# A change to a kernel

A Trainium2 kernel in raw Bass for eight cores. Each change is traced through the code before it is run; then its result is given, and at the end why.

## The inputs

From the reference program:

~~~python
D_MODEL = 1024
BATCH = 1
SEQ = 2048
DEPTH = 1
CHUNK = 64
Q_BLOCK = 128
CONV_WIDTH = 31
D_CONV = D_MODEL // 2
N_HEADS = 4
HEAD_DIM = 64
V_DIM = 2 * HEAD_DIM
D_ATTN = N_HEADS * V_DIM
D_QK = N_HEADS * 2 * HEAD_DIM
N_BRANCH = 2
EPS = 1e-6
IN_GROUPS = (2 * D_CONV, D_CONV, D_QK, D_QK, D_ATTN, D_ATTN, N_BRANCH * D_MODEL)
D_IN = 2 * D_CONV + D_CONV + 2 * D_QK + 2 * D_ATTN + N_BRANCH * D_MODEL
kernel_name = "hybrid_conformer_conv_diff_attn_gated_block"
_drawn_inputs = setup_inputs
def setup_inputs(seed: int = 0) -> dict:
    key = jax.random.key(seed)
    ks = jax.random.split(key, 17)
    n = jax.random.normal
    L = DEPTH
    return {
        "x": n(ks[0], (BATCH, SEQ, D_MODEL), jnp.float32),
        "w_in": n(ks[1], (L, D_MODEL, D_IN), jnp.float32) * D_MODEL ** -0.5,
        "conv_w": n(ks[2], (L, CONV_WIDTH, D_CONV), jnp.float32) * CONV_WIDTH ** -0.5,
        "conv_b": n(ks[3], (L, D_CONV), jnp.float32) * 0.01,
        "conv_ln_g": 1.0 + 0.05 * n(ks[4], (L, D_CONV), jnp.float32),
        "conv_ln_b": 0.01 * n(ks[5], (L, D_CONV), jnp.float32),
        "w_conv_proj": n(ks[6], (L, D_CONV, D_MODEL), jnp.float32) * D_CONV ** -0.5,
        "lambda_q1": 0.1 * n(ks[7], (L, HEAD_DIM), jnp.float32),
        "lambda_k1": 0.1 * n(ks[8], (L, HEAD_DIM), jnp.float32),
        "lambda_q2": 0.1 * n(ks[9], (L, HEAD_DIM), jnp.float32),
        "lambda_k2": 0.1 * n(ks[10], (L, HEAD_DIM), jnp.float32),
        "subln_g": 1.0 + 0.05 * n(ks[11], (L, V_DIM), jnp.float32),
        "w_attn_proj": n(ks[12], (L, D_ATTN, D_MODEL), jnp.float32) * D_ATTN ** -0.5,
        "w_out": n(ks[13], (L, D_MODEL, D_MODEL), jnp.float32) * D_MODEL ** -0.5,
        "norm_pre_g": 1.0 + 0.05 * n(ks[14], (L, D_MODEL), jnp.float32),
        "norm_post_g": 1.0 + 0.05 * n(ks[15], (L, D_MODEL), jnp.float32),
    }
def setup_inputs(seed=0):
    import zlib
    import numpy as np
    out = dict(_drawn_inputs(seed))
    spreads = {}
    factors = {'conv_b': 7.372,
     'conv_ln_b': 8.0,
     'lambda_k1': 21.696,
     'lambda_q2': 21.562,
     'lambda_k2': 40.224,
     'lambda_q1': 8.0}
    for name, (base, spread) in spreads.items():
        noise = np.random.default_rng([zlib.crc32(name.encode()), seed]).standard_normal(out[name].shape)
        drawn = base * np.exp(spread * noise) if base else spread * noise
        out[name] = __import__('jax').numpy.asarray(drawn.astype(out[name].dtype))
    for name, factor in factors.items():
        out[name] = (out[name] * factor).astype(out[name].dtype)
    return out
~~~

## The kernel

This version passes the check below. Parts that the changes do not touch are left out, as marked.

~~~python
import numpy as np
import concourse.bass as bass
from concourse import mybir
F32 = mybir.dt.float32
F32R = mybir.dt.float32r
ALU = mybir.AluOpType
ACT = mybir.ActivationFunctionType
CORES = 8
P = 128
SEQ = 2048
D_MODEL = 1024
D_CONV = 512
N_HEADS = 4
HEAD_DIM = 64
MAPS = 2
CHUNK = 64
TAPS = 31
PAD = TAPS - 1
EPS = 1e-6
LAMBDA_INIT = 0.8 - 0.6
MASKED = -1e30
BANK = 512
BANKS = 8
KD = D_MODEL // P
CT = D_CONV // P
TILES = SEQ // P
OWN = 2
SEG = P + PAD
OWN_T = OWN * SEG
HALO_TILES = -(-OWN_T // P)
HALO_ROWS = -(-OWN_T // HALO_TILES)
STEPS = OWN * N_HEADS
Q_SCALE = HEAD_DIM ** -0.5
A_IN, B_IN, KEY, VALUE, Z_CONV, QUERY, Z_ATTN, GATE0, GATE1, GATE2, GATE3, CONV_OUT = range(12)
GROUPS = 12
CHUNKS = 4
CHUNK_COLS = 1024
LATE_CHUNKS = 4 + KD
GROUP_COLUMN = {A_IN: 0, B_IN: 512, Z_CONV: 1024, QUERY: 1536, KEY: 2048, VALUE: 2560, Z_ATTN: 3072,
                GATE0: 3584, GATE1: 4096, GATE2: 4608, GATE3: 5120}
STREAM = (A_IN, Z_CONV, QUERY, Z_ATTN, GATE0, GATE1, GATE2, GATE3, CONV_OUT)
RING = 5
EARLY_ROWS = 8
GROUP = 4
ROW_TILES = GROUP
KEY_GROUPS = SEQ // P // GROUP
X_SLOTS = 6
SLOT = {0: 4, 1: 5, 2: 4, 3: 5, 4: 0, 5: 1, 6: 2, 7: 3, 10: 4, 11: 5, 8: 0, 9: 1, 14: 2, 15: 3, 12: 0, 13: 1}
LOAD_ORDER = tuple(SLOT)
def before_in_slot(t):
    earlier = [u for u in LOAD_ORDER[:LOAD_ORDER.index(t)] if SLOT[u] == SLOT[t]]
    return earlier[-1] if earlier else None
def turn_in_slot(t):
    return len([u for u in LOAD_ORDER[:LOAD_ORDER.index(t) + 1] if SLOT[u] == SLOT[t]])
SMALL = CT * (TAPS + 3) + 2
def slope(head):
    return 2.0 ** (-8.0 * (head + 1) / N_HEADS)
STEP_ORDER = ((0, 0), (0, 1), (1, 0), (1, 1), (0, 2), (0, 3), (1, 2), (1, 3))
def step_tile(s):
    return STEP_ORDER[s][0]
def step_head(s):
    return STEP_ORDER[s][1]
def last_step(tile):
    return max(s for s in range(STEPS) if step_tile(s) == tile)
def key_blocks(s):
    return (step_tile(s) + 1) * SEQ // OWN // BANK
PAIR = 2
def pieces(s):
    return [(b, m) for b in range(key_blocks(s) // PAIR) for m in range(MAPS)]
FRONT = {2: 2, 3: 2, 4: 2, 5: 1, 6: 2, 7: 2}
TURNED = 2
COPIES_BETWEEN = (4, 5)
SEAM = TILES - 2
def map_parts(s):
    return sum(key_blocks(before) // PAIR for before in range(s + 1))
def scores_of(s):
    return [("s", s, *piece) for piece in pieces(s)] if s < STEPS else []
FIRST = [(("a", 0), 0), (("a", 1), 1), (("a", 2), 2), (("a", 3), 3), (("ssq",), 7), (("b", 0), 4), (("b", 1), 5),
         (("rstd",), 7), (("b", 2), 6), (("b", 3), 7)]
def middle_jobs():
    def tokens(t):
        return [("k", t), ("v", t), ("k_t", t)]
    def own(kind):
        return [(kind, i) for i in range(OWN)]
    def by_columns(g, heads=range(N_HEADS)):
        return [("kt", g, h) for h in heads]
    def values_of(g):
        return [("v", t) for t in range(GROUP * g, min(GROUP * (g + 1), SEAM))]
    jobs = [("zc", c) for c in range(CT)] + tokens(0) + own("q")
    jobs += tokens(1) + own("za") + own("g0") + own("g1") + own("g2") + own("g3")
    jobs += tokens(2) + [("r_t", 1)] + tokens(3) + own("conv_t") + by_columns(1, (0, 1)) + own("conv_back") + by_columns(1, (2, 3))
    jobs += [("yc", i, half) for i in range(OWN) for half in range(2)] + values_of(1)
    jobs += [("r_t", 2)] + by_columns(2) + values_of(2) + [("r_t", 3)] + by_columns(3) + values_of(3)
    return jobs
def last_jobs():
    jobs = [("q_t", 0), ("q_t", 1)]
    for s in range(2):
        jobs += scores_of(s) + [("q_t", s + 2), ("v", SEAM + s)]
    for s in range(2, STEPS):
        mine = scores_of(s)
        turns = [("p_t", s - 2, g) for g in range(key_blocks(s - 2))]
        jobs += mine[:FRONT[s]] + turns[:TURNED] + mine[FRONT[s]:] + turns[TURNED:]
        if s + 2 < STEPS:
            jobs.append(("q_t", s + 2))
        jobs.append(("pv", s - 2))
    last = STEPS - 1
    jobs += [("p_t", last - 1, g) for g in range(key_blocks(last - 1))] + [("o_t", 0), ("pv", last - 1)]
    jobs += [("ya", 0, 0), ("ya", 0, 1)] + [("p_t", last, g) for g in range(key_blocks(last))]
    jobs += [("m_t", 0, 0), ("m_t", 0, 1), ("pv", last), ("out", 0, 0), ("o_t", 1), ("ya", 1, 0), ("ya", 1, 1)]
    jobs += [("m_t", 1, 0), ("m_t", 1, 1), ("out", 0, 1), ("out", 1, 0), ("out", 1, 1)]
    return jobs
BANKS_OF = {"v": (6, 7), "q_t": (4, 5), "s": (0, 2), "p_t": (4, 5),
            "pv": (6, 7), "o_t": (4, 5), "ya": (0, 1), "m_t": (4, 5), "out": (2, 3, 6, 7)}
def place_jobs():
    used, turns, places = [0] * BANKS, {}, {}
    for job, b in FIRST:
        used[b] += 1
        places[job] = (b, used[b])
    for n, job in enumerate(middle_jobs()):
        b = n % BANKS
        used[b] += 1
        places[job] = (b, used[b])
    seam = list(used)
    for job in last_jobs():
        choice = BANKS_OF[job[0]]
        if job[:2] == ("p_t", STEPS - 1) and job[2] >= TURNED:
            choice = (2, 3)
# ... lines 128 to 133 left out
PLACE, USED_BEFORE_SEAM = place_jobs()
LAST_JOB = {A_IN: ("a", 3), B_IN: ("b", 3), Z_CONV: ("zc", 3), QUERY: ("q", 1), Z_ATTN: ("za", 1),
            GATE0: ("g0", 1), GATE1: ("g1", 1), GATE2: ("g2", 1), GATE3: ("g3", 1)}
def stream_at(group, j):
    return STREAM.index(group) * CHUNKS + j
def ring_slot(n):
    last = CHUNKS * STREAM.index(CONV_OUT)
    return n % RING if n < last else (n - last + 2) % (RING - 1)
def ring_before(n):
    earlier = [m for m in range(n) if ring_slot(m) == ring_slot(n)]
    return earlier[-1] if earlier else None
def ring_turn(n):
    return len([m for m in range(n + 1) if ring_slot(m) == ring_slot(n)])
LATE_BY_STEP = {4: 1, 5: 2, 6: 3}
LATE_IN_STEP = {2: (1,), 3: (2, 3), 4: (4,), 5: (5,), 7: (6, 7), 8: (8, 9), 9: (10, 11)}
DISTANCE_STEPS = 4 * SEQ // BANK
class Memory:
    def __init__(self, nc):
        self.nc = nc
        self.base = (nc.sbuf_base + 63) // 64 * 64
    def at(self, name, offset, shape, dtype=F32):
        return self.nc.alloc_sbuf_tensor_at(name, shape, dtype, offset=self.base + offset)
KB = 1024
def build(nc, dram):
    from contextlib import ExitStack
    with ExitStack() as ctx:
        program(nc, ctx, dram)
def program(nc, ctx, dram):
    mem = Memory(nc)
    place = [0]
    def fixed(name, shape, dtype=F32):
        size = int(np.prod(shape[1:])) * 4
        tensor = mem.at(name, place[0], shape, dtype)
        place[0] += (size + 31) // 32 * 32
        return tensor
# ... lines 169 to 250 left out
    rstd_turned = mem.at("rstd_turned", values_at + 29 * KB + 512, [P, P])
    rstd_all = mem.at("rstd_all", values_at + 30 * KB, [P, GROUP * P])
    place[0] = values_at + 16 * KB
    conv_in = fixed("conv_in", [P, CT, OWN_T])
# ... lines 255 to 268 left out
        half = 8 * KB * (s % 2)
# ... lines 270 to 290 left out
    banks = ctx.enter_context(nc.psum_tensor("banks", [P, BANKS, BANK], F32))
    def sem(name):
        return ctx.enter_context(nc.semaphore(name))
# ... lines 294 to 331 left out
    attn_hi_ready, mixed_ready, mixed_hi_ready = sem("attn_hi_ready"), sem("mixed_ready"), sem("mixed_hi_ready")
    out_ssq_ready, out_step, out_rstd_ready = sem("out_ssq_ready"), sem("out_step"), sem("out_rstd_ready")
    gained_ready, out_sum_ready = sem("gained_ready"), sem("out_sum_ready")
    y_ready, y_stored = sem("y_ready"), sem("y_stored")
    def bank(job):
        b = PLACE[job][0]
        if job[0] == "s":
            return banks[:, b:b + PAIR, :].rearrange("p b c -> p (b c)")
        return banks[:, b, :]
    def wait_filled(engine, job):
        b, count = PLACE[job]
        engine.wait_ge(filled[b], count)
    def wait_drained(engine, job):
        b, count = PLACE[job]
        engine.wait_ge(drained[b], count)
    def drains(job):
        return drained[PLACE[job][0]]
    def wait_late_split(engine, chunk):
        engine.wait_ge(late_lo_ready, chunk + 1)
    def wait_used(engine, n):
        group, j = STREAM[n // CHUNKS], n % CHUNKS
        if j == CHUNKS - 1:
            wait_filled(engine, LAST_JOB[group])
        else:
            engine.wait_ge(w_used, (CHUNKS - 1) * (n // CHUNKS) + j + 1)
    def x_high(t):
        return x_parts[:, SLOT[t], 0, :, :]
    def x_low(t):
        return x_parts[:, SLOT[t], 1, :, :]
    def wait_x(engine, ready, t):
        engine.wait_ge(ready, LOAD_ORDER.index(t) + 1)
    def column_turn(g, h):
        return N_HEADS * (g - 1) + h
    def group_columns(g):
        return slice(GROUP * P * g, GROUP * P * (g + 1))
    def own_cols(i):
        return slice(i * SEG + PAD, (i + 1) * SEG)
    def rows_slot(t):
        return 0 if t < EARLY_ROWS else 1 + (t - EARLY_ROWS) % 2
    def rows_tile(t):
        return rows_early if t < EARLY_ROWS else rows_late[(t - EARLY_ROWS) % 2]
    block = ctx.enter_context(nc.Block())
    @block.sync
    def _(sp):
        def load_first():
            for k in range(2):
                part = slice(k * BANK, (k + 1) * BANK)
                sp.dma_start(w_raw[0][:, part], dram["w_early"][CHUNKS * A_IN, :, part])\
                    .then_inc((first_w_loaded, w_loaded[0])[k], 16)
        def load_constants():
            sp.dma_start(lam_in[:, :, :], dram["lambdas"].to_broadcast((P, 4, HEAD_DIM))).then_inc(const_loaded, 16)
            sp.dma_start(small[:, :], dram["small"]).then_inc(const_loaded, 16)
            sp.dma_start(sub_gain[:, :], dram["sub_gain"].to_broadcast((P, P))).then_inc(const_loaded, 16)
        def load_stream(group, chunks=range(CHUNKS)):
            for j in chunks:
                n = stream_at(group, j)
                if n >= RING:
                    wait_used(sp, ring_before(n))
                sp.dma_start(w_raw[ring_slot(n)][:, :], dram["w_early"][CHUNKS * group + j, :, :])\
                    .then_inc(w_loaded[ring_slot(n)], 16)
        def load_b(j):
            sp.dma_start(b_raw[j][:, :], dram["w_early"][CHUNKS * B_IN + j, :, :]).then_inc(b_loaded[j], 16)
        def load_kv(n, j):
            sp.dma_start(kv_raw[n][:, 2 * j:2 * j + 2, :].rearrange("p k c -> p (k c)"),
                         dram["w_early"][CHUNKS * (KEY, VALUE)[n] + j, :, :]).then_inc(kv_loaded[n][j], 16)
# ... lines 397 to 419 left out
        def turn_rstd(g):
            wait_drained(sp, ("r_t", g))
            sp.dma_start(dram["rstd_rows"][GROUP * g:GROUP * (g + 1), :], rstd_turned[0:GROUP, :])\
                .then_inc(rstd_stored, 16)
            sp.wait_ge(rstd_stored, 16 * g)
            if g >= 2:
                wait_drained(sp, ("kt", g - 1, N_HEADS - 1))
            sp.dma_start(rstd_all[:, :], dram["rstd_rows"][GROUP * g:GROUP * (g + 1), :].rearrange("t p -> (t p)")
                         .unsqueeze(0).to_broadcast((P, GROUP * P))).then_inc(rstd_loaded, 16)
        def spill_gates(n):
            for i in range(OWN):
                wait_drained(sp, (f"g{n}", i))
            sp.dma_start(dram["gate_spill"][n], gate_piece[:, :, :]).then_inc(gate_spilled[n], 16)
# ... lines 433 to 515 left out
        for job in scores_of(STEPS - 1):
# ... lines 517 to 533 left out
    def _(act):
        def split_own(k):
            act.wait_ge(first_own_loaded if k == 0 else own_loaded[k // 2], 16)
            nc.scalar.activation(own_hi[:, k, :], own_raw[:, k, :], ACT.Copy, scale=norm_g[:, k:k + 1])\
                .then_inc(own_hi_ready, 1)
        def square_own(j):
            if j >= 2:
                act.wait_ge(summed_step, 2 * (j - 2) + 1)
            nc.scalar.activation(squared[j % 2][:, :, :], own_raw[:, 2 * j:2 * j + 2, :], ACT.Square)\
                .then_inc(squared_ready, 1)
        def split_first(k):
            part = slice(k * BANK, (k + 1) * BANK)
            act.wait_ge((first_w_loaded, w_loaded[0])[k], 16)
            nc.scalar.copy(w_hi[0][:, part], w_raw[0][:, part]).then_inc((first_w_hi, w_hi_ready)[k], 1)
        def split_w(group, chunks=range(CHUNKS)):
            for j in chunks:
                n = stream_at(group, j)
                slot = ring_slot(n)
                act.wait_ge(w_loaded[slot], 16 * ring_turn(n))
                nc.scalar.copy(w_hi[slot][:, :], w_raw[slot][:, :]).then_inc(w_hi_ready, 1)
        def split_b(j):
            act.wait_ge(b_loaded[j], 16)
            nc.scalar.copy(b_hi[j][:, :], b_raw[j][:, :]).then_inc(b_hi_ready, 1)
        def split_kv(n, j):
            act.wait_ge(kv_loaded[n][j], 16)
            for k in (2 * j, 2 * j + 1):
                nc.scalar.activation(kv_hi[n][:, k, :], kv_raw[n][:, k, :], ACT.Copy, scale=norm_g[:, k:k + 1])\
                    .then_inc(kv_hi_ready[n], 1)
        def split_x(t):
            act.wait_ge(x_loaded[SLOT[t]], 16 * turn_in_slot(t))
            nc.scalar.copy(x_high(t), x_raw[SLOT[t]][:, :, :]).then_inc(x_hi_ready, 1)
        def measure(t):
            turn = t + 1 if t < EARLY_ROWS else (t - EARLY_ROWS) // 2 + 1
            act.wait_ge(rows_loaded[rows_slot(t)], 16 * turn)
            nc.scalar.activation(rows_tile(t)[:, :], rows_tile(t)[:, :], ACT.Square, accum_out=ssq[:, t:t + 1])\
                .then_inc(ssq_ready, 1)
        def project_out(job, i, out, func):
            wait_filled(act, job)
            nc.scalar.activation(out, bank(job), func, scale=own_rstd[:, i:i + 1]).then_inc(drains(job), 1)
        def gates_out(n):
            if n >= 1:
                act.wait_ge(gate_spilled[n - 1], 16)
            for i in range(OWN):
                project_out((f"g{n}", i), i, gate_piece[:, i, :], ACT.Sigmoid)
        def sigmoid_b(c):
            wait_drained(act, ("b", c))
            nc.scalar.activation(b_rows[:, c % 2, :], b_rows[:, c % 2, :], ACT.Sigmoid).then_inc(b_sigmoid, 1)
# ... lines 581 to 589 left out
        def scale_keys(t):
            wait_filled(act, ("k", t))
            act.wait_ge(rstd_ready, t + 1)
            if t >= 2:
                wait_filled(act, ("k_t", t - 2))
            nc.scalar.activation(k_rows[:, t % 2, :], bank(("k", t)), ACT.Copy,
                                 scale=rstd[:, t:t + 1]).then_inc(drains(("k", t)), 1)
        def split_keys(t):
            wait_filled(act, ("k_t", t))
            turned = bank(("k_t", t)).rearrange("p (h c) -> p h c", h=N_HEADS)
            for m in range(MAPS):
                rows = slice(m * HEAD_DIM, (m + 1) * HEAD_DIM)
                nc.scalar.copy(keys[rows, :, m, t * P:(t + 1) * P], turned[rows, :, :]).then_inc(k_hi_ready, 1)
        def split_columns(g, h):
            n = column_turn(g, h)
            wait_drained(act, ("kt", g, h))
            for m in range(MAPS):
                rows = slice(m * HEAD_DIM, (m + 1) * HEAD_DIM)
                nc.scalar.copy(keys[rows, h, m, group_columns(g)], k_rows[rows, n % 2, :]).then_inc(kt_hi_ready, 1)
        def turn_norms(g):
            wait_filled(act, ("r_t", g))
            if g >= 2:
                act.wait_ge(rstd_stored, 16 * (g - 1))
            nc.scalar.copy(rstd_turned[0:GROUP, :], bank(("r_t", g))[0:GROUP, 0:P]).then_inc(drains(("r_t", g)), 1)
        act.dma_start(own_first, dram["own_first"]).then_inc(first_own_loaded, 16)
        act.dma_start(own_raw[:, 1, :], dram["own_cols"][:, 1, :]).then_inc(own_loaded[0], 16)
# ... lines 616 to 637 left out
        split_w(Z_CONV, (2, 3))
        split_x(0)
        split_kv(0, 0)
        split_kv(0, 1)
# ... lines 642 to 657 left out
        split_keys(0)
        split_x(1)
        measure(1)
        act.wait_ge(own_rstd_ready, 2)
        split_w(QUERY, (2, 3))
        split_x(2)
        measure(2)
        split_w(Z_ATTN, (0, 1))
        for i in range(OWN):
            project_out(("q", i), i, q_raw[:, i, :], ACT.Copy)
        split_w(Z_ATTN, (2, 3))
        scale_keys(1)
        split_w(GATE0, (0,))
        split_keys(1)
        split_w(GATE0, (1,))
        split_x(3)
        split_w(GATE0, (2,))
        measure(3)
        for i in range(OWN):
            project_out(("za", i), i, attn_gate[:, i, :], ACT.Silu)
        split_w(GATE0, (3,))
        split_w(GATE1, (0, 1))
        gates_out(0)
        split_w(GATE1, (2, 3))
        measure(4)
        split_w(GATE2, (0, 1))
        gates_out(1)
        split_w(GATE2, (2, 3))
        measure(5)
        split_w(GATE3, (0, 1))
        gates_out(2)
        split_w(GATE3, (2, 3))
        measure(6)
        split_w(CONV_OUT, (0,))
        measure(7)
        gates_out(3)
        split_w(CONV_OUT, (1,))
        for t in (7, 4, 5, 6):
            split_x(t)
        scale_keys(2)
        split_w(CONV_OUT, (2,))
        split_keys(2)
        split_w(CONV_OUT, (3,))
        turn_norms(1)
        scale_keys(3)
        split_keys(3)
        split_columns(1, 0)
        split_columns(1, 1)
        conv_swish()
        nc.scalar.activation(coef[:, 0, :], ones[:, 0:2], ACT.Exp)
        act.wait_ge(conv_act, 1)
        nc.scalar.copy(conv_hi[:, :, :], conv_out[:, :, :]).then_inc(conv_hi_ready, 1)
        split_x(10)
        split_columns(1, 2)
        split_x(11)
        split_columns(1, 3)
        measure(8)
        measure(9)
        split_x(8)
        measure(10)
        split_x(9)
        measure(11)
        split_x(14)
        measure(12)
        split_x(15)
        turn_norms(2)
        measure(13)
        split_columns(2, 0)
        measure(14)
        split_columns(2, 1)
        measure(15)
        split_columns(2, 2)
        split_columns(2, 3)
        split_x(12)
        split_x(13)
        turn_norms(3)
        for h in range(N_HEADS):
            split_columns(3, h)
        def split_query(s):
            if s >= 2:
                wait_filled(act, ("s", s - 2, *pieces(s - 2)[-1]))
            wait_filled(act, ("q_t", s))
            turned = bank(("q_t", s))[:, 0:MAPS * P].rearrange("p (m c) -> p m c", m=MAPS)
            nc.scalar.copy(q_parts[:, s % 2, :, 0, :], turned).then_inc(q_hi_ready, 1)
        def exps(s, maps=range(MAPS)):
            n = key_blocks(s) * BANK
            act.wait_ge(max_ready, s + 1)
            for m in maps:
                row = scores[:, s % 2, m, 0:n]
                nc.scalar.activation(row, row, ACT.Exp, bias=neg_max[:, s % 2, m:m + 1], scale=slope(step_head(s)),
                                     accum_out=row_sum[:, s, m:m + 1]).then_inc(exp_ready, 1)
        def copy_probs(s):
            if s >= 2:
                wait_filled(act, ("pv", s - 2))
            for g in range(key_blocks(s)):
                job = ("p_t", s, g)
                wait_filled(act, job)
                nc.scalar.copy(probs_t[s][:, 4 * g:4 * (g + 1), :].rearrange("p k c -> p (k c)"), bank(job))\
                    .then_inc(drains(job), 1)
        def measure_out(s):
            job = ("pv", s)
            wait_filled(act, job)
            nc.scalar.activation(bank(job)[:, P:2 * P], bank(job)[:, 0:P], ACT.Square,
                                 accum_out=o_ssq[:, s:s + 1]).then_inc(o_ssq_ready, 1)
        def split_attention(i):
            wait_filled(act, ("o_t", i))
            nc.scalar.copy(attn_hi[:, i, :, :].rearrange("p c n -> p (c n)"), bank(("o_t", i))).then_inc(attn_hi_ready, 1)
        def split_mixed(i):
            for g in range(2):
                wait_filled(act, ("m_t", i, g))
                nc.scalar.copy(mixed_hi[i][:, 4 * g:4 * (g + 1), :].rearrange("p k c -> p (k c)"), bank(("m_t", i, g)))\
                    .then_inc(mixed_hi_ready, 1)
        def square_rows(i, half):
            job = ("out", i, half)
            wait_filled(act, job)
            nc.scalar.activation(squares[:, i, half, :], bank(job), ACT.Square,
                                 accum_out=out_ssq[:, i, half:half + 1]).then_inc(out_ssq_ready, 1)
        def split_late(n):
            act.wait_ge(late_loaded[n], 16)
            nc.scalar.copy(late_hi[n][:, :], late_raw[n][:, :]).then_inc(late_hi_ready, 1)
# ... lines 778 to 811 left out
        for half in range(2):
            square_rows(1, half)
    @block.gpsimd
    def _(pool):
# ... lines 816 to 877 left out
        def double_query(s):
            if s >= 2:
                wait_filled(pool, ("q_t", s - 2))
            i, h = step_tile(s), step_head(s)
            wait_drained(pool, ("q", i))
# ... lines 883 to 903 left out
    def _(dve):
        def subtract_high(out, raw, high, signal):
            nc.vector.tensor_tensor(out, raw, high.bitcast(F32), ALU.subtract).then_inc(signal, 1)
        def split_w(group, chunks=range(CHUNKS)):
            for j in chunks:
                n = stream_at(group, j)
                dve.wait_ge(w_hi_ready, n + 1)
                slot = ring_slot(n)
                subtract_high(w_lo[slot][:, :], w_raw[slot][:, :], w_hi[slot][:, :], w_lo_ready)
        def split_own(k):
            dve.wait_ge(own_hi_ready, k + 1)
            nc.vector.scalar_tensor_tensor(out=own_lo[:, k, :], in0=own_raw[:, k, :], scalar=norm_g[:, k:k + 1],
                                           in1=own_hi[:, k, :].bitcast(F32), op0=ALU.mult, op1=ALU.subtract)\
                .then_inc(own_lo_ready, 1)
# ... lines 918 to 927 left out
        def split_b(j):
            dve.wait_ge(b_hi_ready, j + 1)
            subtract_high(b_lo[j][:, :], b_raw[j][:, :], b_hi[j][:, :], b_lo_ready)
        def split_kv(n, j):
            for k in (2 * j, 2 * j + 1):
                dve.wait_ge(kv_hi_ready[n], k + 1)
                nc.vector.scalar_tensor_tensor(out=kv_lo[n][:, k, :], in0=kv_raw[n][:, k, :], scalar=norm_g[:, k:k + 1],
                                               in1=kv_hi[n][:, k, :].bitcast(F32), op0=ALU.mult, op1=ALU.subtract)\
                    .then_inc(kv_lo_ready[n], 1)
        def split_x(t):
            wait_x(dve, x_hi_ready, t)
            subtract_high(x_low(t), x_raw[SLOT[t]][:, :, :], x_high(t), x_lo_ready)
        def drain_a(c):
            wait_filled(dve, ("a", c))
            nc.vector.tensor_tensor(conv_in[:, c, :], bank(("a", c))[:, 0:OWN_T], rstd_cols[:, :], ALU.mult)\
                .then_inc(drains(("a", c)), 1)
        def drain_b(c):
            if c >= 2:
                dve.wait_ge(conv_in_ready, c - 1)
            wait_filled(dve, ("b", c))
            nc.vector.tensor_tensor(b_rows[:, c % 2, :], bank(("b", c))[:, 0:OWN_T], rstd_cols[:, :], ALU.mult)\
                .then_inc(drains(("b", c)), 1)
        def gate_in(c):
            dve.wait_ge(b_sigmoid, c + 1)
            wait_drained(dve, ("a", c))
            nc.vector.tensor_tensor(conv_in[:, c, :], conv_in[:, c, :], b_rows[:, c % 2, :], ALU.mult)\
                .then_inc(conv_in_ready, 1)
        def drain_z(c):
            job = ("zc", c)
            wait_filled(dve, job)
            cols = rstd_cols[:, :].rearrange("p (i n) -> p i n", i=OWN)[:, :, PAD:SEG]
            nc.vector.tensor_tensor(z_conv[:, c, :].rearrange("p (i n) -> p i n", i=OWN),
                                    bank(job)[:, 0:OWN * P].rearrange("p (i n) -> p i n", i=OWN), cols, ALU.mult)\
                .then_inc(drains(job), 1)
        def conv_taps(first, end):
            for tap in range(first, end):
                for c in range(CT):
# ... lines 965 to 972 left out
                    nc.vector.scalar_tensor_tensor(out=dst, in0=src, scalar=taps[:, c, tap:tap + 1], in1=dst,
                                                   op0=ALU.mult, op1=ALU.add).then_inc(conv_step, 1)
        def scale_values(t):
            wait_filled(dve, ("v", t))
            dve.wait_ge(value_scale_ready, t + 1)
            if t == 4:
                dve.wait_ge(conv_spilled, 16)
            if t == 10:
                dve.wait_ge(ssq_ready, TILES)
            nc.vector.tensor_scalar(values[:, t, :], bank(("v", t)), value_scale[:, t:t + 1], None, ALU.mult)\
                .then_inc(drains(("v", t)), 1)
# ... lines 984 to 992 left out
        def layer_rows(i):
            job = ("conv_t", i)
            dve.wait_ge(ln_rstd_ready, i + 1)
            nc.vector.tensor_scalar(ln_rows[:, i, :], bank(job), ln_moments[:, i, 0:1], ln_rstd[:, i:i + 1],
                                    ALU.subtract, ALU.mult).then_inc(drains(job), 1)
        def gate_conv(i, half):
            job = ("yc", i, half)
            cols = slice(half * BANK, (half + 1) * BANK)
            wait_filled(dve, job)
            dve.wait_ge(gate_c_loaded, 32)
            nc.vector.tensor_tensor(gate_c[:, i, cols], bank(job), gate_c[:, i, cols], ALU.mult)\
                .then_inc(drains(job), 1)
        def split_keys(t):
            job = ("k_t", t)
            dve.wait_ge(k_hi_ready, 2 * (t + 1))
            turned = bank(job).rearrange("p (h c) -> p h c", h=N_HEADS)
            for m in range(MAPS):
                high = slice(m * HEAD_DIM, (m + 1) * HEAD_DIM)
                low = slice((1 - m) * HEAD_DIM, (2 - m) * HEAD_DIM)
                done = nc.vector.tensor_tensor(keys[low, :, m, t * P:(t + 1) * P], turned[high, :, :],
                                               keys[high, :, m, t * P:(t + 1) * P].bitcast(F32), ALU.subtract)
            done.then_inc(drains(job), 1)
        def scale_columns(g, h):
            job, n = ("kt", g, h), column_turn(g, h)
            wait_filled(dve, job)
            dve.wait_ge(rstd_loaded, 16 * g)
            if n == 0:
                wait_filled(dve, ("k_t", ROW_TILES - 1))
            if n >= 2:
                dve.wait_ge(kt_lo_ready, n - 1)
            nc.vector.tensor_tensor(k_rows[:, n % 2, :], bank(job), rstd_all[:, :], ALU.mult).then_inc(drains(job), 1)
        def split_columns(g, h):
            n = column_turn(g, h)
            dve.wait_ge(kt_hi_ready, MAPS * (n + 1))
            for m in range(MAPS):
                high = slice(m * HEAD_DIM, (m + 1) * HEAD_DIM)
                low = slice((1 - m) * HEAD_DIM, (2 - m) * HEAD_DIM)
                done = nc.vector.tensor_tensor(keys[low, h, m, group_columns(g)], k_rows[high, n % 2, :],
                                               keys[high, h, m, group_columns(g)].bitcast(F32), ALU.subtract)
            done.then_inc(kt_lo_ready, 1)
        def split_query(s):
            job = ("q_t", s)
            dve.wait_ge(q_hi_ready, s + 1)
            turned = bank(job)[:, 0:MAPS * P].rearrange("p (m c) -> p m c", m=MAPS)
            subtract_high(q_parts[:, s % 2, :, 1, :], turned, q_parts[:, s % 2, :, 0, :], drains(job))
        def add_distance(s, b, m):
            job = ("s", s, b, m)
            if b > 0:
                wait_drained(dve, ("s", s, b - 1, m))
            elif s >= 2:
                dve.wait_ge(probs_ready, map_parts(s - 2))
            wait_filled(dve, job)
            first = (SEQ // OWN) * (OWN - 1 - step_tile(s)) + b * PAIR * BANK
            nc.vector.tensor_tensor_reduce(out=scores[:, s % 2, m, b * PAIR * BANK:(b + 1) * PAIR * BANK],
                                           in0=bank(job), in1=distance[:, first:first + PAIR * BANK], scale=1.0,
                                           scalar=row_max[:, s % 2, b - 1, m:m + 1] if b > 0 else -3e38,
                                           op0=ALU.add, op1=ALU.max,
                                           accum_out=row_max[:, s % 2, b, m:m + 1]).then_inc(drains(job), 1)
        def negate_max(s):
            for m in range(MAPS):
                wait_drained(dve, ("s", s, key_blocks(s) // PAIR - 1, m))
            nc.vector.tensor_scalar(neg_max[:, s % 2, :], row_max[:, s % 2, key_blocks(s) // PAIR - 1, :],
                                    -slope(step_head(s)), None, ALU.mult).then_inc(max_ready, 1)
        def invert_sum(s):
            dve.wait_ge(exp_ready, MAPS * (s + 1))
            nc.vector.reciprocal(coef[:, s, 0:1], row_sum[:, s, 1:2]).then_inc(coef_step, 1)
        def set_coefficient(s):
            dve.wait_ge(coef_step, 2 * s + 1)
            nc.vector.tensor_scalar(coef[:, s, 1:2], row_sum[:, s, 0:1], coef[:, s, 0:1], neg_lambda,
                                    ALU.mult, ALU.mult).then_inc(coef_step, 1)
# ... lines 1063 to 1070 left out
                                               op0=ALU.mult, op1=ALU.add).then_inc(probs_ready, 1)
        def gate_out(s):
            job = ("pv", s)
            i, cols = step_tile(s), slice(step_head(s) * P, (step_head(s) + 1) * P)
            dve.wait_ge(o_rstd_ready, s + 1)
            nc.vector.scalar_tensor_tensor(out=attn_gate[:, i, cols], in0=bank(job)[:, 0:P], scalar=o_rstd[:, s:s + 1],
                                           in1=attn_gate[:, i, cols], op0=ALU.mult, op1=ALU.mult)\
                .then_inc(drains(job), 1)
        def copy_attention(i):
            wait_filled(dve, ("o_t", i))
            nc.vector.tensor_copy(attn_hi[:, i, :, :].rearrange("p c n -> p (c n)"), bank(("o_t", i)))\
                .then_inc(attn_hi_ready, 1)
        def split_attention(i):
            dve.wait_ge(attn_hi_ready, i + 1)
            subtract_high(attn_lo[:, i, :, :].rearrange("p c n -> p (c n)"), bank(("o_t", i)),
                          attn_hi[:, i, :, :].rearrange("p c n -> p (c n)"), drains(("o_t", i)))
        def split_late(n):
            dve.wait_ge(late_hi_ready, n + 1)
            subtract_high(late_lo[n][:, :], late_raw[n][:, :], late_hi[n][:, :], late_lo_ready)
        def mix(i, half):
            job = ("ya", i, half)
            cols = slice(half * BANK, (half + 1) * BANK)
            wait_filled(dve, job)
            nc.vector.tensor_tensor(mixed[i][:, cols], bank(job), gate_back[:, i, cols], ALU.mult)\
                .then_inc(drains(job), 1)
            wait_drained(dve, job)
            nc.vector.tensor_tensor(mixed[i][:, cols], mixed[i][:, cols], conv_back[:, i, cols], ALU.add)\
                .then_inc(mixed_ready, 1)
        def apply_gain(i, half):
            job = ("out", i, half)
            cols = slice(half * BANK, (half + 1) * BANK)
            dve.wait_ge(out_ssq_ready, 2 * i + half + 1)
            nc.vector.tensor_tensor(gained[:, i, cols], bank(job), post_g[:, cols], ALU.mult)\
                .then_inc(gained_ready, 1)
        def finish_rows(i):
            dve.wait_ge(out_ssq_ready, 2 * i + 1)
            nc.vector.tensor_scalar(out_sum[:, i:i + 1], out_ssq[:, i, 0:1], D_MODEL * EPS, None, ALU.add)\
                .then_inc(out_sum_ready, 1)
            dve.wait_ge(out_ssq_ready, 2 * (i + 1))
            dve.wait_ge(out_sum_ready, i + 1)
            nc.vector.tensor_scalar(out_var[:, i:i + 1], out_ssq[:, i, 1:2], out_sum[:, i:i + 1], 1.0 / D_MODEL,
                                    ALU.add, ALU.mult).then_inc(out_step, 1)
            apply_gain(i, 1)
            dve.wait_ge(out_rstd_ready, i + 1)
            for half in range(2):
                cols = slice(half * BANK, (half + 1) * BANK)
                dve.wait_ge(gained_ready, 2 * i + half + 1)
                nc.vector.scalar_tensor_tensor(out=gained[:, i, cols], in0=gained[:, i, cols],
                                               scalar=out_rstd[:, i:i + 1], in1=x_own[:, i, cols],
                                               op0=ALU.mult, op1=ALU.add).then_inc(y_ready, 1)
        def set_distance(b):
            part = distance[:, b * BANK:(b + 1) * BANK]
            done = DISTANCE_STEPS // (SEQ // BANK) * b
            if b == 0:
                dve.wait_ge(const_set, 5)
            else:
                dve.wait_ge(masks_step, done)
            nc.vector.tensor_scalar(masks[:, :], part, position[:, 1:2], MASKED, ALU.is_ge, ALU.mult)\
                .then_inc(masks_step, 1)
            dve.wait_ge(masks_step, done + 1)
            nc.vector.tensor_scalar(part, part, position[:, 0:1], None, ALU.subtract).then_inc(masks_step, 1)
            dve.wait_ge(masks_step, done + 2)
            nc.vector.scalar_tensor_tensor(out=part, in0=part, scalar=-1.0, in1=part, op0=ALU.mult, op1=ALU.min)\
                .then_inc(masks_step, 1)
            dve.wait_ge(masks_step, done + 3)
            nc.vector.tensor_tensor(part, part, masks[:, :], ALU.add).then_inc(masks_step, 1)
        def split_mixed(i):
            for g in range(2):
                dve.wait_ge(mixed_hi_ready, 2 * i + g + 1)
                part = slice(4 * g, 4 * (g + 1))
                subtract_high(mixed_lo[i][:, part, :].rearrange("p k c -> p (k c)"), bank(("m_t", i, g)),
                              mixed_hi[i][:, part, :].rearrange("p k c -> p (k c)"), drains(("m_t", i, g)))
        for j in range(CHUNKS):
            split_own(2 * j)
# ... lines 1145 to 1183 left out
        drain_b(1)
        split_x(0)
        split_kv(0, 0)
        split_kv(0, 1)
# ... lines 1188 to 1203 left out
        split_w(QUERY, (0, 1))
        scale_values(0)
        split_keys(0)
        split_x(1)
        split_w(QUERY, (2, 3))
        conv_taps(2, 6)
        split_x(2)
        conv_taps(6, 9)
        split_w(Z_ATTN, (0, 1))
# ... lines 1213 to 1216 left out
        conv_taps(12, 13)
        scale_values(1)
        split_keys(1)
        split_w(GATE0, (1,))
        split_x(3)
        split_w(GATE0, (2,))
        conv_taps(13, 15)
# ... lines 1224 to 1244 left out
        for t in (7, 4, 5, 6):
            split_x(t)
        conv_taps(29, 30)
        scale_values(2)
        split_keys(2)
        split_w(CONV_OUT, (2,))
        conv_taps(30, 31)
        split_w(CONV_OUT, (3,))
        scale_values(3)
        split_keys(3)
        for i in range(OWN):
# ... lines 1256 to 1266 left out
        dve.wait_ge(conv_hi_ready, 1)
        subtract_high(conv_lo[:, :, :], conv_out[:, :, :], conv_hi[:, :, :], conv_lo_ready)
        split_x(10)
        for h in range(2, N_HEADS):
            scale_columns(1, h)
            split_columns(1, h)
        split_x(11)
        for i in range(OWN):
            for half in range(2):
                gate_conv(i, half)
        scale_values(4)
        split_x(8)
        scale_values(5)
        split_x(9)
        scale_values(6)
        split_x(14)
        scale_values(7)
        split_x(15)
        for h in range(N_HEADS):
            scale_columns(2, h)
            split_columns(2, h)
        scale_values(8)
        split_x(12)
        scale_values(9)
        split_x(13)
        scale_values(10)
        scale_values(11)
        for h in range(N_HEADS):
            scale_columns(3, h)
            set_distance(h)
            split_columns(3, h)
        for t in range(12, SEAM):
            scale_values(t)
        dve.wait_ge(attn_gate_set, 1)
        dve.wait_ge(masks_step, DISTANCE_STEPS)
        split_query(0)
        split_query(1)
        for s in range(2):
            for piece in pieces(s):
                add_distance(s, *piece)
            negate_max(s)
            split_query(s + 2)
            if s == 1:
                invert_sum(0)
                set_coefficient(0)
                subtract_maps(0)
            scale_values(SEAM + s)
            if s == 0:
                split_late(0)
        for s in range(2, STEPS - 1):
            for piece in pieces(s):
                add_distance(s, *piece)
            if s in LATE_BY_STEP:
                split_late(LATE_BY_STEP[s])
            invert_sum(s - 1)
            negate_max(s)
            set_coefficient(s - 1)
            if s >= 3:
                gate_out(s - 3)
            if s + 2 < STEPS:
                split_query(s + 2)
            subtract_maps(s - 1)
        last = STEPS - 1
        for piece in pieces(last)[:FRONT[last]]:
            add_distance(last, *piece)
        split_late(4)
        invert_sum(last - 1)
        set_coefficient(last - 1)
        subtract_maps(last - 1)
# ... lines 1336 to 1363 left out
        dve.wait_ge(x_own_loaded, 16)
        apply_gain(0, 0)
        split_mixed(1)
        finish_rows(0)
        apply_gain(1, 0)
        finish_rows(1)
    @block.tensor
    def _(pe):
# ... lines 1372 to 1380 left out
        def fills(last, job):
            last.then_inc(filled[PLACE[job][0]], 1)
        def three(out, high, low, w_high, w_low, first, last):
            for part, (a, w) in enumerate(((high, w_high), (low, w_high), (high, w_low))):
                done = nc.tensor.matmul(out, a, w, start=first and part == 0, stop=last and part == 2)
            return done
        def wait_w(group, j):
            pe.wait_ge(w_lo_ready, stream_at(group, j) + 1)
        def channels(slot, k, c):
            cols = slice((k % 2) * BANK + c * P, (k % 2) * BANK + (c + 1) * P)
            return w_hi[slot][:, cols], w_lo[slot][:, cols]
# ... lines 1392 to 1427 left out
        def spread_rstd():
            out = claim(("rstd",))
            pe.wait_ge(diag_ready, HALO_TILES)
            done = nc.tensor.matmul(out[:, 0:HALO_TILES * HALO_ROWS], ones[0:HALO_ROWS, :],
                                    diag[0:HALO_ROWS, :, :].rearrange("p j n -> p (j n)"), start=True, stop=True)
            fills(done, ("rstd",))
# ... lines 1434 to 1444 left out
        def turn(job, sources, width=P):
            out = claim(job)
            for j, source in enumerate(sources):
                done = nc.tensor.transpose(out[:, j * width:(j + 1) * width], source, ident[:, :])
            fills(done, job)
        def token_rows(kind, t):
            n = ("k", "v").index(kind)
            wait_x(pe, x_lo_ready, t)
            out = claim((kind, t))
            for k in range(KD):
                pe.wait_ge(kv_lo_ready[n], k + 1)
                done = three(out, x_high(t)[:, k, :], x_low(t)[:, k, :], kv_hi[n][:, k, :], kv_lo[n][:, k, :],
                             k == 0, k == KD - 1)
            fills(done, (kind, t))
        def turn_keys(t):
            wait_drained(pe, ("k", t))
            pe.wait_ge(const_set, 4)
            turn(("k_t", t), [k_rows[:, t % 2, h * P:(h + 1) * P] for h in range(N_HEADS)])
        def key_columns(g, h):
            for t in range(GROUP * g, GROUP * (g + 1)):
                wait_x(pe, x_lo_ready, t)
            out = claim(("kt", g, h))
            cols = slice(h * P, (h + 1) * P)
            slots = x_parts[:, :, :, :, :].rearrange("p (a b) y k n -> p a b y k n", b=2)
            picked = slice(0, 3, 2) if g == 2 else slice(0, 2)
            for k in range(KD):
                high, low = slots[:, picked, :, 0, k, :], slots[:, picked, :, 1, k, :]
                for part, (w, x) in enumerate(((kv_hi[0], high), (kv_hi[0], low), (kv_lo[0], high))):
                    done = nc.tensor.matmul(out.rearrange("p (a b n) -> p a b n", a=2, b=2), w[:, k, cols], x,
                                            start=k == 0 and part == 0, stop=k == KD - 1 and part == 2)
            fills(done, ("kt", g, h))
        def turn_norms(g):
            pe.wait_ge(rstd_ready, GROUP * (g + 1))
            out = claim(("r_t", g))
            done = nc.tensor.transpose(out[0:GROUP, 0:P], rstd[:, GROUP * g:GROUP * (g + 1)], ident[:, :])
            fills(done, ("r_t", g))
        def tokens(t):
            token_rows("k", t)
            token_rows("v", t)
            turn_keys(t)
        def own_channels(kind, group):
# ... lines 1486 to 1523 left out
                                     w_lo[slot][:, cols], c == 0, c == CT - 1)
                    fills(done, ("yc", i, half))
        own_channels("zc", Z_CONV)
        tokens(0)
        own_rows("q", QUERY)
        tokens(1)
        own_rows("za", Z_ATTN)
        own_rows("g0", GATE0)
        own_rows("g1", GATE1)
        own_rows("g2", GATE2)
        own_rows("g3", GATE3)
        tokens(2)
        turn_norms(1)
        tokens(3)
        pe.wait_ge(conv_step, TAPS * CT)
        for i in range(OWN):
            turn(("conv_t", i), [conv_out[:, c, i * P:(i + 1) * P] for c in range(CT)])
        key_columns(1, 0)
        key_columns(1, 1)
        for i in range(OWN):
            wait_drained(pe, ("conv_t", i))
            turn(("conv_back", i), [ln_rows[:, i, c * P:(c + 1) * P] for c in range(CT)])
        key_columns(1, 2)
        key_columns(1, 3)
        conv_out_rows()
        for t in range(GROUP, 2 * GROUP):
            token_rows("v", t)
        for g in range(2, KEY_GROUPS):
            turn_norms(g)
            for h in range(N_HEADS):
                key_columns(g, h)
            for t in range(GROUP * g, min(GROUP * (g + 1), SEAM)):
                token_rows("v", t)
        def turn_query(s):
            pe.wait_ge(q_doubled, s + 1)
            turn(("q_t", s), [q_twice[:, s % 2, m, :, :].rearrange("p r d -> p (r d)") for m in range(MAPS)])
        def score(s, b, m):
            job = ("s", s, b, m)
            out = claim(job)
            if b == 0 and m == 0:
                wait_drained(pe, ("q_t", s))
                wait_drained(pe, ("k_t", ROW_TILES - 1))
                pe.wait_ge(kt_lo_ready, column_turn(key_blocks(s) - 1, N_HEADS - 1) + 1)
            for half in range(PAIR):
                block = PAIR * b + half
                for part in range(2):
                    done = nc.tensor.matmul(out[:, half * BANK:(half + 1) * BANK], q_parts[:, s % 2, m, part, :],
                                            keys[:, step_head(s), m, block * BANK:(block + 1) * BANK],
                                            start=part == 0, stop=part == 1)
            fills(done, job)
        def turn_probs(s, first=0, end=SEQ // BANK):
            for g in range(first, min(end, key_blocks(s))):
                pe.wait_ge(probs_ready, map_parts(s - 1) + g // PAIR + 1)
                turn(("p_t", s, g), [probs[s][:, k * P:(k + 1) * P] for k in range(4 * g, 4 * (g + 1))])
        def times_values(s, first=0, end=TILES):
            job = ("pv", s)
            out = claim(job) if first == 0 else bank(job)
            tiles = 4 * key_blocks(s)
            for k in range(first, min(end, tiles)):
                if k == 0:
                    wait_drained(pe, ("v", tiles - 1))
                if k % 4 == 0:
                    wait_drained(pe, ("p_t", s, k // 4))
# ... lines 1587 to 1589 left out
            if end >= tiles:
                fills(done, job)
        def turn_attention(i):
            wait_drained(pe, ("pv", last_step(i)))
            turn(("o_t", i), [attn_gate[:, i, h * P:(h + 1) * P] for h in range(N_HEADS)])
        def late(n, half):
            cols = slice(half * BANK, (half + 1) * BANK)
            return late_hi[n][:, cols], late_lo[n][:, cols]
        def attention_out(i, half):
            wait_drained(pe, ("o_t", i))
            job = ("ya", i, half)
            out = claim(job)
            for h in range(N_HEADS):
                wait_late_split(pe, h)
                done = three(out, attn_hi[:, i, h, :], attn_lo[:, i, h, :], *late(h, half), h == 0, h == N_HEADS - 1)
            fills(done, job)
        def turn_mixed(i):
            for g in range(2):
                pe.wait_ge(mixed_ready, 2 * i + g + 1)
                turn(("m_t", i, g), [mixed[i][:, k * P:(k + 1) * P] for k in range(4 * g, 4 * (g + 1))])
        def project_mixed(i, half, k_tiles):
            job = ("out", i, half)
            out = claim(job) if k_tiles[0] == 0 else bank(job)
            for k in k_tiles:
                if k % 4 == 0:
                    wait_drained(pe, ("m_t", i, k // 4))
                wait_late_split(pe, CHUNKS + k)
                done = three(out, mixed_hi[i][:, k, :], mixed_lo[i][:, k, :], *late(CHUNKS + k, half),
                             k == 0, k == KD - 1)
            if k_tiles[-1] == KD - 1:
                fills(done, job)
        turn_query(0)
        turn_query(1)
        for s in range(2):
            for piece in pieces(s):
                score(s, *piece)
            turn_query(s + 2)
            token_rows("v", SEAM + s)
        for s in range(2, STEPS):
            mine = pieces(s)
            for piece in mine[:FRONT[s]]:
                score(s, *piece)
            turn_probs(s - 2, end=TURNED)
            for piece in mine[FRONT[s]:]:
                score(s, *piece)
            turn_probs(s - 2, first=TURNED)
            if s + 2 < STEPS:
                turn_query(s + 2)
            times_values(s - 2)
        turn_probs(STEPS - 2)
        times_values(STEPS - 2, end=CHUNKS)
        turn_attention(0)
        times_values(STEPS - 2, first=CHUNKS)
        attention_out(0, 0)
        attention_out(0, 1)
        turn_probs(STEPS - 1)
        times_values(STEPS - 1, end=TILES // 2)
        turn_mixed(0)
        times_values(STEPS - 1, first=TILES // 2)
        project_mixed(0, 0, range(KD))
        turn_attention(1)
        project_mixed(0, 1, range(2))
        attention_out(1, 0)
        attention_out(1, 1)
        project_mixed(0, 1, range(2, KD // 2))
        turn_mixed(1)
        project_mixed(0, 1, range(KD // 2, KD))
        for half in range(2):
            project_mixed(1, half, range(KD))
def kernel(x, w_in, conv_w, conv_b, conv_ln_g, conv_ln_b, w_conv_proj, lambda_q1, lambda_k1, lambda_q2,
# ... lines 1660 to 1662 left out
    def columns(w):
        return np.ascontiguousarray(w[0].reshape(-1, P).T)
    def chunked(w):
        if w.shape[1] == BANK:
            w = w.reshape(CHUNKS, 2, P, BANK).transpose(0, 2, 1, 3)
        return w.reshape(-1, P, CHUNK_COLS)
# ... lines 1669 to 1687 left out
    for core in range(CORES):
# ... lines 1689 to 1703 left out
    dram = {name: nc.dram_tensor(name, a.shape, F32, kind="ExternalInput").ap() for name, a in in_maps[0].items()}
    dram["y"] = nc.dram_tensor("y", (OWN, P, D_MODEL), F32, kind="ExternalOutput").ap()
    dram["gate_spill"] = nc.dram_tensor("gate_spill", (4, P, OWN, BANK), F32, kind="Internal").ap()
    dram["rstd_rows"] = nc.dram_tensor("rstd_rows", (TILES, P), F32, kind="Internal").ap()
    dram["conv_spill"] = nc.dram_tensor("conv_spill", (P, OWN, D_MODEL), F32, kind="Internal").ap()
# ... lines 1709 to 1713 left out
~~~

## The check

Each version is built for the chip and then run in the instruction-level simulator with its race detector on. The run must end, and the outputs must be finite and agree with the reference within bounds. A version can fail by a data race, a semaphore race, a deadlock, NaN or inf, wrong values, a read of memory that it has not written, or a refusal by the build. The simulator fills memory that was never written with NaN and refuses most reads of bytes that still belong to an earlier tile.

## Change 1, to the kernel above

~~~diff
--- before.py
+++ after.py
@@ -85,15 +85,15 @@
     def by_columns(g, heads=range(N_HEADS)):
         return [("kt", g, h) for h in heads]
     def values_of(g):
-        return [("v", t) for t in range(GROUP * g, min(GROUP * (g + 1), SEAM))]
+        return [("v", t) for t in range(GROUP * g, GROUP * (g + 1))]
     jobs = [("zc", c) for c in range(CT)] + tokens(0) + own("q")
     jobs += tokens(1) + own("za") + own("g0") + own("g1") + own("g2") + own("g3")
     jobs += tokens(2) + [("r_t", 1)] + tokens(3) + own("conv_t") + by_columns(1, (0, 1)) + own("conv_back") + by_columns(1, (2, 3))
     jobs += [("yc", i, half) for i in range(OWN) for half in range(2)] + values_of(1)
-    jobs += [("r_t", 2)] + by_columns(2) + values_of(2) + [("r_t", 3)] + by_columns(3) + values_of(3)
+    jobs += [("r_t", 2)] + by_columns(2) + values_of(2) + [("r_t", 3)] + by_columns(3)
     return jobs
 def last_jobs():
-    jobs = [("q_t", 0), ("q_t", 1)]
+    jobs = [("v", SEAM - 2), ("q_t", 0), ("q_t", 1), ("v", SEAM - 1)]
     for s in range(2):
         jobs += scores_of(s) + [("q_t", s + 2), ("v", SEAM + s)]
     for s in range(2, STEPS):
@@ -692,13 +692,15 @@
         measure(7)
         gates_out(3)
         split_w(CONV_OUT, (1,))
-        for t in (7, 4, 5, 6):
-            split_x(t)
+        split_x(7)
+        split_x(4)
         scale_keys(2)
+        split_x(5)
+        split_x(6)
         split_w(CONV_OUT, (2,))
         split_keys(2)
+        turn_norms(1)
         split_w(CONV_OUT, (3,))
-        turn_norms(1)
         scale_keys(3)
         split_keys(3)
         split_columns(1, 0)
@@ -1099,10 +1101,11 @@
         def apply_gain(i, half):
             job = ("out", i, half)
             cols = slice(half * BANK, (half + 1) * BANK)
-            dve.wait_ge(out_ssq_ready, 2 * i + half + 1)
+            wait_filled(dve, job)
             nc.vector.tensor_tensor(gained[:, i, cols], bank(job), post_g[:, cols], ALU.mult)\
                 .then_inc(gained_ready, 1)
         def finish_rows(i):
+            apply_gain(i, 1)
             dve.wait_ge(out_ssq_ready, 2 * i + 1)
             nc.vector.tensor_scalar(out_sum[:, i:i + 1], out_ssq[:, i, 0:1], D_MODEL * EPS, None, ALU.add)\
                 .then_inc(out_sum_ready, 1)
@@ -1110,7 +1113,6 @@
             dve.wait_ge(out_sum_ready, i + 1)
             nc.vector.tensor_scalar(out_var[:, i:i + 1], out_ssq[:, i, 1:2], out_sum[:, i:i + 1], 1.0 / D_MODEL,
                                     ALU.add, ALU.mult).then_inc(out_step, 1)
-            apply_gain(i, 1)
             dve.wait_ge(out_rstd_ready, i + 1)
             for half in range(2):
                 cols = slice(half * BANK, (half + 1) * BANK)
@@ -1295,12 +1297,12 @@
             scale_columns(3, h)
             set_distance(h)
             split_columns(3, h)
-        for t in range(12, SEAM):
-            scale_values(t)
+        scale_values(SEAM - 2)
         dve.wait_ge(attn_gate_set, 1)
         dve.wait_ge(masks_step, DISTANCE_STEPS)
         split_query(0)
         split_query(1)
+        scale_values(SEAM - 1)
         for s in range(2):
             for piece in pieces(s):
                 add_distance(s, *piece)
@@ -1552,7 +1554,7 @@
             turn_norms(g)
             for h in range(N_HEADS):
                 key_columns(g, h)
-            for t in range(GROUP * g, min(GROUP * (g + 1), SEAM)):
+            for t in range(GROUP * g, min(GROUP * (g + 1), SEAM - 2)):
                 token_rows("v", t)
         def turn_query(s):
             pe.wait_ge(q_doubled, s + 1)
@@ -1618,8 +1620,10 @@
                              k == 0, k == KD - 1)
             if k_tiles[-1] == KD - 1:
                 fills(done, job)
+        token_rows("v", SEAM - 2)
         turn_query(0)
         turn_query(1)
+        token_rows("v", SEAM - 1)
         for s in range(2):
             for piece in pieces(s):
                 score(s, *piece)
~~~

### Trace

1. The diff, hunk by hunk.
 - `values_of` loses the SEAM cap and `values_of(3)` leaves `middle_jobs`. `last_jobs` now opens with v12, q_t0, q_t1, v13. Touched: PLACE counts, banks 3, 4, 6, 7, and USED_BEFORE_SEAM.
 - ACT: x splits 7 and 4, `scale_keys(2)`, x splits 5 and 6. `turn_norms(1)` moves ahead of the split of CONV_OUT chunk 3. Touched: `x_hi_ready`, `w_hi_ready`, k_rows, rstd_turned.
 - DVE `apply_gain`: the wait on `out_ssq_ready` becomes `wait_filled(dve, job)`. In `finish_rows`, `apply_gain(i, 1)` moves to the front.
 - DVE: v12 is scaled before `split_query(0)`, v13 after `split_query(1)`.
 - PE: the middle loop ends at tile 11; v12 and v13 are issued around the first two query turns.

2. Do PE order and the job table agree? Middle count: zc 4, tokens0 3, q 2, tokens1 3, za and gates 10, tokens2 3, r_t1, tokens3 3, conv_t 2, kt1 2, conv_back 2, kt1 2, yc 4, v4-7 4. That is 45. Then r_t2 (n=45), kt2 (46-49), v8-11 (50-53), r_t3 (54, bank 6), kt3 (55-58, banks 7, 0, 1, 2). PE for g=2 runs `range(8, min(12, 12))`, four tiles; for g=3 it runs `range(12, 12)`, none. It then issues v12, q_t0, q_t1, v13, s of step 0, q_t2, v14. This is the table's order, and no earlier middle place moves.

3. Can the banks deadlock at the seam? The choice for v is (6, 7). The placement rule is partly left out (`place_jobs`, `claim`). If the choice alternates, v12 takes bank 6 after r_t3, which ACT drains in `turn_norms(3)`, and v13 takes bank 7 after kt(3,0), which DVE drains in `scale_columns(3, 0)`. q_t0 and q_t1 use 4 and 5, last held by v10 and v11, both scaled by DVE before the kt3 loop. DVE runs v12, query 0, query 1, v13. PE needs none of DVE's query splits to fill v13. ACT's `split_query(0)` waits for q_t0 only. No printed wait forms a cycle.

4. Are values 12 and 13 written before use? `times_values` waits `wait_drained(pe, ("v", tiles - 1))`: v7 for tile 0, v15 for tile 1. Under alternation v14 reclaims v12's bank, v15 reclaims v13's, and pv claims 6 and 7 afterwards. The first 16-tile product is pv2, behind all of these. `value_scale_ready >= 14` asks for nothing new. The values are ordered.

5. Does v13's later read of x slot 1 or `kv_hi[1]` meet a reuse? v14 and v15 already read the weights later still. x slot 1 holds tile 13, the last load in that slot. Previously a filled q_t0 implied that v13 had been computed; now it does not. Whether q_parts or late weights overlay slot 1 lies in omitted allocation lines and in `load_late`. This stays undecided and carries no weight.

6. Do the x splits keep their counts? LOAD_ORDER starts 0..7, so DVE's first wait there, for tile 7, is `x_hi_ready >= 8`, while ACT's four splits run 7, 4, 5, 6 and raise it from 4 to 8. DVE therefore waits for all four, which now includes ACT passing `scale_keys(2)`. Is that a cycle? `scale_keys(2)` needs `filled` of k2 and `rstd_ready >= 3`. PE reaches k2 (n=22, bank 6) after g3. Bank 6's previous job, n=14, is g0's, drained by `gates_out(0)`. Tile 2's low part was made long before. GATE3's low halves precede CONV_OUT chunk 2 in DVE's counted order, and the printed gap between the x loop and that chunk holds no other weight split, so they precede the x loop. k2 does not need x 7. PE waits `x_lo_ready` for tiles 4 to 7, maximum 8, so its key columns start after all four low halves. The printed part closes.

7. Can `turn_norms(1)` stall chunk 3 for ever? It waits r_t1, which PE fills after tokens(2) with `rstd_ready >= 8`. `measure(7)` precedes it on ACT. r_t1 is n=25, bank 1, after n=17 (g1), drained by `gates_out(1)`. tokens(2) needs `scale_keys(2)`, issued earlier on ACT, and no printed DVE line between supplies rstd. `make_rstd` is left out, but no cycle is visible. `w_hi_ready` still climbs in chunk order. rstd_turned's reader is SP's DMA behind `wait_drained(sp, ("r_t", 1))`, unchanged.

8. What now orders DVE's read of the output banks? ACT runs
 `wait_filled(act, job)` then `nc.scalar.activation(squares[...], bank(job), ACT.Square, ...)...then_inc(out_ssq_ready, 1)`.
 DVE now runs
 `wait_filled(dve, job)` then `nc.vector.tensor_tensor(gained[:, i, cols], bank(job), post_g[:, cols], ALU.mult)`.
 Both wait for the same PE increment and both read all 512 fp32 columns on all 128 partitions. The old wait `2 * i + half + 1` put DVE behind the square: 1, 2, 3, 4 for (0,0), (0,1), (1,0), (1,1). It is gone, and no printed wait replaces it.

9. Could another chain still separate them? For (0,0), DVE first passes `x_own_loaded`, which is unrelated to the square. For (0,1), `apply_gain(0, 1)` now comes before both `out_ssq_ready` waits in `finish_rows(0)`. For (1,0), DVE comes after `finish_rows(0)`, which waits `out_ssq_ready >= 2` and `out_rstd_ready >= 1`; that covers row tile 0 only. ACT's closing lines are `for half in range(2): square_rows(1, half)`, needing 3 and 4, and `apply_gain(1, 0)` waits neither. For (1,1), `finish_rows(1)` calls `apply_gain(1, 1)` first, while ACT squares (1,1) on the same fill. PE's increment releases both engines, and both may already be idle at this tail.

10. Are two reads harmless? As data dependencies they would be. The Trainium skill's PSUM page says otherwise: ScalarE and VectorE reading the same bank × quadrant together raise `PSUM_COLLISION`, reads against reads included, and can return wrong data. The printed code elsewhere puts DVE behind ACT on a shared bank: `k_hi_ready`, `q_hi_ready`, `mixed_hi_ready`, and `o_rstd_ready`. The question ends in an unordered bank conflict.

11. Remaining counts: `gained_ready` still rises (0,0), (0,1), (1,0), (1,1) to 4, and the final loop waits 1 to 4. The operands of `apply_gain` stay legal, with one PSUM input and SBUF output. The arithmetic is unchanged.

12. Weighing: the seam and ACT reorderings show no printed cycle or missing write. The unordered ACT and DVE reads of an output bank follow directly from the replaced wait, with (1,1) exposed most clearly. The forecast is a PSUM bank conflict reported as a data race. The remaining doubt is whether the detector counts two reads as a conflict.

Verdict before the run: it fails with a data race (chance of passing: 23 in 100).

### Result

The version failed with a data race.

~~~text
PsumBankConflict: PSUM bank conflict (core 0): DVE READ(banks) and the earlier Activation READ(banks) both use PSUM bank 2, partitions 0-31, and nothing orders them: the earlier instruction is Activation instruction #248 and engine DVE is only synchronized with Activation instructions through #247.
Prior Instruction I-939 : ACT Activation wait:S[filled2]>=23 out=[dt.float32@squares_218_set:[[2048, 128], [1, 512]], dt.float32@out_ssq_75_set:[[4, 128], [1, 1]]] in=[dt.float32@banks_set+1024:[[4096, 128], [1, 512]], 0, 1, 0] func=ActivationFunctionType.Square  update:S[out_ssq_ready]++1
Current Instruction I-2096 : DVE TensorTensor wait:S[filled2]>=23 out=[dt.float32@gained_217_set:[[2048, 128], [1, 512]]] in=[dt.float32@banks_set+1024:[[4096, 128], [1, 512]], dt.float32@post_g_212_set:[[1024, 128], [1, 512]]] op=AluOpType.mult  update:S[gained_ready]++1
~~~

## Trying a fix

Steps 8 and 9 found this fault: `filled2` at 23 releases both Activation I-939, the `Square`, and DVE I-2096, `apply_gain`, on bank 2. DVE is synchronized only through Activation #247, not #248. Restoring the `out_ssq_ready` wait inside `apply_gain` orders every output pair.

~~~diff
--- before.py
+++ after.py
@@ -1102,5 +1102,5 @@
             job = ("out", i, half)
             cols = slice(half * BANK, (half + 1) * BANK)
-            wait_filled(dve, job)
+            dve.wait_ge(out_ssq_ready, 2 * i + half + 1)
             nc.vector.tensor_tensor(gained[:, i, cols], bank(job), post_g[:, cols], ALU.mult)\
                 .then_inc(gained_ready, 1)
~~~

The waits become 1, 2, 3 and 4, so each DVE read follows its square and, through it, the fill. `apply_gain(i, 1)` stays first in `finish_rows`; a cycle would need the second square to wait for `out_sum_ready`, which is unlikely in the left-out lines. The run reached the output tail, so an earlier fault in the moved value tiles is less likely. Passing is expected. Chance of passing: 93 in 100.

The patched version passed the check.

The run confirms that the restored wait clears the report and that the seam and ACT moves pass the check with it; no hunk was run alone, and no chip ran the patched version. It cures the fault. It gives up DVE's read at the fill, and `out_sum` now starts after both squares. Untried: keep `wait_filled` and put `square_rows` behind `gained_ready`. The forecast's remark on `out_sum_ready` rests on left-out lines.

## Why change 1 failed

Two engines may not access one PSUM bank × quadrant at once, reads against reads included; the rule comes from the message and from the Trainium skill's PSUM page. The wait on `out_ssq_ready`, which the square raises on completion, protected these reads before the change. The page measures such overlapping reads on trn2 as `PSUM_COLLISION` with mostly wrong data, so a chip is harmed whenever the two overlap.

The trace in hindsight. Steps 8 to 10 hold and decided it. Step 12 called (1,1) "exposed most clearly"; the run stopped at an earlier pair in bank 2. It is (0,0), since the message gives `squares`, `out_ssq` and `gained` no offset, and step 9 had covered it. Step 9's "needing 3 and 4" is loose: the closing squares wait for their fills and raise `out_ssq_ready` to 3 and 4. The races at the other three output jobs were not run separately, and the restored wait orders them too. Steps 3 and 4 guessed bank alternation, and steps 5 and 7 leaned on left-out lines. The patched version keeps the seam and ACT reorderings, so those doubts close for this check. The failing run also settles step 12's doubt: the detector counts two reads.

To carry over. When a wait on another engine's result is dropped or replaced, for example by a wait on the PE fill, check whether that other engine also reads or writes the same PSUM bank and quadrant. The old wait may be the only thing separating the two accesses, even where no data passes between them.
